# A change to a kernel

A Trainium2 kernel in raw Bass. Each change is traced through the code before it is run; then its result is given, and at the end why.

## The inputs

From the reference program:

~~~python
D_MODEL = 1024
BATCH = 1
SEQ = 512
DEPTH = 1
DEC_BATCH = 8
DEC_SEQ = 16
PAST_LEN = 256
CHUNK = 64
N_META = 16
META_CHUNK = -1
Q_BLOCK = 128
D_CONV = D_MODEL
CONV_W = 3
N_HEADS = 8
D_QK = 64
D_V = 2 * D_QK
D_ATTN = N_HEADS * D_V
PROJ_SIZES = (D_CONV, D_CONV, D_CONV, N_HEADS * 2 * D_QK, N_HEADS * 2 * D_QK, D_ATTN, D_MODEL, D_MODEL)
PROJ_SPLITS = (D_CONV, 2 * D_CONV, 3 * D_CONV, 3 * D_CONV + N_HEADS * 2 * D_QK, 3 * D_CONV + N_HEADS * 4 * D_QK, 3 * D_CONV + N_HEADS * 4 * D_QK + D_ATTN, 3 * D_CONV + N_HEADS * 4 * D_QK + D_ATTN + D_MODEL)
D_PROJ = 3 * D_CONV + N_HEADS * 4 * D_QK + D_ATTN + 2 * D_MODEL
N_GROUPS = 4
EXP_PER_GROUP = 8
N_EXPERTS = N_GROUPS * EXP_PER_GROUP
TOP_K_INNER = 2
D_EXPERT = D_MODEL // 4
ALPHA = (2.0 * DEPTH) ** 0.25
BETA = (8.0 * DEPTH) ** -0.25
LN_EPS = 1e-5
RMS_EPS = 1e-5
kernel_name = 'hybrid_conv_diffattn_hmoe_stream_step'
_drawn_inputs = setup_inputs
def setup_inputs(seed: int = 0) -> dict:
    key = jax.random.key(seed)
    ks = jax.random.split(key, 24)
    nrm = jax.random.normal
    f32 = jnp.float32
    return {
        'x_prompt': nrm(ks[0], (BATCH, SEQ, D_MODEL), f32),
        'x_sample': nrm(ks[1], (DEC_BATCH, DEC_SEQ, D_MODEL), f32),
        'cache_k': nrm(ks[2], (DEPTH, DEC_BATCH, N_META + PAST_LEN, N_HEADS, 2 * D_QK), f32),
        'cache_v': nrm(ks[3], (DEPTH, DEC_BATCH, N_META + PAST_LEN, N_HEADS, D_V), f32),
        'state_conv': nrm(ks[4], (DEPTH, DEC_BATCH, CONV_W - 1, D_CONV), f32),
        'meta_tokens': nrm(ks[5], (N_META, D_MODEL), f32),
        'w_in': nrm(ks[6], (DEPTH, D_MODEL, D_PROJ), f32) * D_MODEL ** -0.5,
        'conv_w': nrm(ks[7], (DEPTH, CONV_W, D_CONV), f32) * CONV_W ** -0.5,
        'lambda_qk': nrm(ks[8], (DEPTH, 4, D_QK), f32) * 0.1,
        'subln_g': 1.0 + 0.02 * nrm(ks[9], (DEPTH, D_V), f32),
        'w_branch': nrm(ks[10], (DEPTH, 2, D_CONV, D_MODEL), f32) * D_CONV ** -0.5,
        'w_out': nrm(ks[11], (DEPTH, D_MODEL, D_MODEL), f32) * (D_MODEL ** -0.5 * BETA),
        'ln1_g': 1.0 + 0.02 * nrm(ks[12], (DEPTH, D_MODEL), f32),
        'ln1_b': 0.02 * nrm(ks[13], (DEPTH, D_MODEL), f32),
        'w_group': nrm(ks[14], (DEPTH, D_MODEL, N_GROUPS), f32) * D_MODEL ** -0.5,
        'b_group': 0.01 * nrm(ks[15], (DEPTH, N_GROUPS), f32),
        'w_router': nrm(ks[16], (DEPTH, D_MODEL, N_EXPERTS), f32) * D_MODEL ** -0.5,
        'b_router': 0.01 * nrm(ks[17], (DEPTH, N_EXPERTS), f32),
        'w_gate_up': nrm(ks[18], (DEPTH, N_EXPERTS, D_MODEL, 2 * D_EXPERT), f32) * D_MODEL ** -0.5,
        'w_down': nrm(ks[19], (DEPTH, N_EXPERTS, D_EXPERT, D_MODEL), f32) * (D_EXPERT ** -0.5 * BETA),
        'ln2_g': 1.0 + 0.02 * nrm(ks[20], (DEPTH, D_MODEL), f32),
        'ln2_b': 0.02 * nrm(ks[21], (DEPTH, D_MODEL), f32),
    }
def setup_inputs(seed=0):
    import zlib
    import numpy as np
    out = dict(_drawn_inputs(seed))
    spreads = {}
    factors = {'subln_g': 6.148, 'b_group': 174.034, 'b_router': 8.0, 'ln2_g': 25.573, 'ln2_b': 23.831}
    for name, (base, spread) in spreads.items():
        noise = np.random.default_rng([zlib.crc32(name.encode()), seed]).standard_normal(out[name].shape)
        drawn = base * np.exp(spread * noise) if base else spread * noise
        out[name] = jnp.asarray(drawn.astype(out[name].dtype))
    for name, factor in factors.items():
        out[name] = (out[name] * factor).astype(out[name].dtype)
    return out
~~~

## The kernel

This version passes the check below. Parts that the changes do not touch are left out, as marked.

~~~python
from contextlib import ExitStack
import concourse.bass as bass
import numpy as np
from concourse import mybir
F32 = mybir.dt.float32
F32R = mybir.dt.float32r
U32 = mybir.dt.uint32
I32 = mybir.dt.int32
ALU = mybir.AluOpType
ACT = mybir.ActivationFunctionType
AX = mybir.AxisListType
P = 128
D = 1024
KT = D // P
META, SEQ, STREAMS, NEW, PAST = 16, 512, 8, 16, 256
SAMPLE = STREAMS * NEW
T = META + SEQ + SAMPLE
TOK = SEQ + SAMPLE
HALF = T // 2
TB = TOK // P
# ... lines 21 to 26 left out
ALPHA = 2.0 ** 0.25
EPS = 1e-5
SCALE = 64 ** -0.5
MASKED = -1e30
EXPERTS, PER_GROUP, GROUPS = 32, 8, 4
DE = 256
SPARE = (2 * TOK) // (P + 1)
BLOCKS = EXPERTS + SPARE
ROUND = 1.5 * 2 ** 23
NONE = 1 << 15
COL = {"h": 0, "bg": D, "cg": 2 * D, "q": 3 * D, "k": 4 * D, "v": 5 * D, "gc": 6 * D, "ga": 7 * D}
UNITS = ["h", "cg", "bg", "gc", "ga", "k", "v", "q"]
NU = len(UNITS)
C_ID, C_SPREAD, C_MASK, C_UPPER = 0, 128, 384, 640
C_GROUP, C_EXPERT, C_BLOCK, C_FIRST, C_SIGN, C_TOKEN, C_COLUMN = 768, 800, 832, 848, 880, 881, 892
# ... lines 42 to 64 left out
def slab(nc, ctx, name, floats):
    base = (nc.sbuf_base + 31) // 32 * 32
    ctx.enter_context(nc.sbuf_tensor(name, [P, floats], F32))
    return lambda name, shape, dt, at: nc.alloc_sbuf_tensor_at(name, shape, dt, offset=base + 4 * at)
def project_and_attend(nc, d, keep):
    with ExitStack() as ctx:
        sb = lambda name, shape, dt=F32: ctx.enter_context(nc.sbuf_tensor(name, shape, dt))
        pb = lambda name, shape: ctx.enter_context(nc.psum_tensor(name, shape, F32))
        sem = lambda name: ctx.enter_context(nc.semaphore(name))
        yc, ya, const = keep["yc"], keep["ya"], keep["const"]
# ... lines 75 to 114 left out
        ident = const[:, C_ID:C_ID + P]
# ... lines 116 to 129 left out
        exp_done = [s["exp_done0"], s["exp_done1"]]
# ... lines 131 to 152 left out
        def columns(u, half):
            first, w = (0, HALF) if UNITS[u] in ("h", "cg", "k", "v") else (META, TOK // 2)
# ... lines 155 to 217 left out
        def _(pe):
# ... lines 219 to 251 left out
            def unit(i, u, attend):
                n = NU * i + u
                pe.wait_ge(s["split_lo"], n + 1)
                first = u == 0 and not attend
# ... lines 256 to 303 left out
            def turn_cache(i, f):
                if f % 2 == 0:
                    bank, full, free, n = bank_t, "t_full", "t_free", fill_t(i, f // 2)
                else:
                    bank, full, free, n = bank_o, "o_full", "o_free", fill_o(i, f // 2) + 1
# ... lines 309 to 437 left out
        def _(act):
# ... lines 439 to 519 left out
            def take_rows(i, n):
                if n == 0:
                    wait(act, s["kv_stored"], 96 * i)
                rows = (k_rows, v_rows)[n]
# ... lines 524 to 530 left out
                which = "kv"[n]
# ... lines 532 to 633 left out
        def _(v):
# ... lines 635 to 775 left out
            def split_head(k):
                v.wait_ge(s["ya_hi_done"], k + 1)
                v.tensor_tensor(ya_lo[:, k], ya[:, k], ya_hi[:, k].bitcast(F32), ALU.subtract).then_inc(s["ya_lo_done"], 1)
            def evict_branch(br, m, par):
                n = BRANCH[br] + m
                v.wait_ge(s["gate_ready"], KT * br + m + 1)
                for half in range(2):
# ... lines 783 to 785 left out
                    v.tensor_tensor(to, bank_u[half][:, 0:TOK // 2], gate[:, par, cols], ALU.mult).then_inc(evicted[half], 1)
            def norm_and_evict(i):
                n = BRANCH[0] + NU - 1
                v.wait_ge(s["o_free"], fill_o(i, O_NORM) + 2)
                for half in range(2):
# ... lines 791 to 794 left out
                    v.tensor_tensor(one(yc, NU - 1, cols), bank_u[half][:, 0:TOK // 2], gate[:, (NU - 1) % 2, cols], ALU.mult).then_inc(evicted[half], 1)
# ... lines 796 to 853 left out
            def second_branch(q, par, end):
# ... lines 855 to 859 left out
                if end:
                    v.wait_ge(s["gate_ready"], 2 * KT)
                    for half in range(2):
                        cols = slice(TOK // 2 * half, TOK // 2 * (half + 1))
                        v.wait_ge(s["half_done"], 2 * (BRANCH[1] + m) + half + 1)
                        v.tensor_tensor(gated[:, cols], bank_u[half][:, 0:TOK // 2], gate[:, par, cols], ALU.mult).then_inc(evicted[half], 1)
                        v.drain()
                        v.tensor_tensor(one(yc, m, cols), gated[:, cols], one(yc, m, cols), ALU.add).then_inc(s["merged_done"], 1)
# ... lines 868 to 872 left out
                v.tensor_tensor(one(yc, m), gated, one(yc, m), ALU.add).then_inc(s["merged_done"], 1)
                v.wait_ge(s["merged_hi"], m + 1)
                v.tensor_tensor(one(x_lo, m), one(yc, m), one(x_hi, m).bitcast(F32), ALU.subtract)
            turns(v, body, second_branch)
def route(nc, d, keep):
    with ExitStack() as ctx:
# ... lines 879 to 884 stand in the diff
        w_raw = [keep["w_out_raw"][:, k, :] for k in range(2)]
        w_raw += keep["w_out_late"] + [up[:, 2 * k:2 * k + 2, :].rearrange("p a n -> p (a n)") for k in range(3)]
        w_hi, w_lo = (keep[n][:].rearrange("p (k n) -> p k n", n=D) for n in ("w_hi_space", "w_lo_space"))
        x_rows = sb("rx_rows", [P, 2, D])
        free = keep["ya"][:].rearrange("p k t -> p (k t)")
        pre, hT = free[:, 0:2 * D].rearrange("p (b n) -> p b n", n=D), free[:, 2 * D:3 * D].rearrange("p (k c) -> p k c", k=KT)
        ln_g, ln_b = free[:, 3 * D:4 * D], free[:, 4 * D:5 * D]
        w_router, b_router = sb("w_router_sb", [P, KT, 36]), sb("b_router_sb", [P, 36])
        stats, mv, scratch, eps = sb("stats", [P, 12]), sb("mv", [P, 2]), sb("scratch1", [P, 4]), sb("eps1", [P, 1])
        logits = sb("logits", [P, EXPERTS])
        group8, top8, idx8 = sb("group8", [P, 8]), sb("top8", [P, 8]), sb("idx8", [P, 8], U32)
        group_f, picks = sb("group_f", [P, 1]), sb("picks", [P, TB, 2])
        masked, both = sb("masked", [P, EXPERTS]), sb("both", [P, TB, EXPERTS])
# ... lines 898 to 908 stand in the diff
        bank_table = bank[1][0]
        tile_logits = lambda b: bank_l[:, 64 * b:64 * b + 36] if b < TB - 1 else bank_h[0][:, 0:36]
        w_loaded, rows_in = keep["w_out_in"], keep["rows_in"]
        x_loaded, h_stored = ([sem(f"{n}{x}") for x in range(2)] for n in ("x_loaded", "h_stored"))
        small_in, split_hi, split_lo, out_done, taken = (sem(n) for n in ("small_in", "split_hi", "split_lo", "out_done", "taken"))
        var_ready, root_done, h_ready, h_turned, h_taken, logits_done, logits_taken = (sem(n) for n in (
# ... lines 915 to 921 stand in the diff
                sp.dma_start(w_raw[k], d["w_out"][0, P * k:P * (k + 1), :]).then_inc(w_loaded[k], 16)
            for k in range(2, 4):
                sp.dma_start(x_rows[:, k - 2], d["x_prompt"][0, P * (k - 2):P * (k - 1), :]).then_inc(x_loaded[k - 2], 16)
            sp.dma_start(column[:], d["const"][:, C_COLUMN:C_END]).then_inc(small_in, 16)
            sp.dma_start(ln_g, d["ln1_g"].to_broadcast((P, D))).then_inc(small_in, 16)
            sp.dma_start(ln_b, d["ln1_b"].to_broadcast((P, D))).then_inc(small_in, 16)
# ... lines 928 to 936 left out
            for b in range(2, TB):
                src = d["x_prompt"][0, P * b:P * (b + 1), :] if b < QB else d["x_sample"].rearrange("s q d -> (s q) d")
                sp.wait_ge(taken, b - 1)
# ... lines 940 to 942 left out
                sp.dma_start(d["h_rows"][P * b:P * (b + 1), :], h[:, b, :]).then_inc(h_stored[b % 2], 16)
# ... lines 944 to 949 stand in the diff
            def out_rows(b):
                wait(pe, taken, b - 1)
                for k in range(KT):
                    if k == 6 and b > 0:
                        turn_h(b - 1)
                    rows = slice(P * b, P * (b + 1))
# ... lines 956 to 982 left out
            def prefix(b):
                pe.wait_ge(both_ready, b + 1)
                pe.matmul(bank_c[:, EXPERTS * b:EXPERTS * (b + 1)], const[:, C_UPPER:C_UPPER + P], both[:, b, :],
                          start=(b == 0), stop=True, skip_group_check=True)
                out = bank_c[:, EXPERTS * (b + 1):EXPERTS * (TB + 1)].rearrange("p (t e) -> p t e", e=EXPERTS)
                pe.matmul(out, ones[:], both[:, b:b + 1, :].to_broadcast((P, TB - b, EXPERTS)),
                          start=False, stop=True, skip_group_check=True).then_inc(prefixed, 1)
            def table(b):
                pe.wait_ge(placed, 2 * (b + 1))
# ... lines 992 to 1001 stand in the diff
            for b in range(TB):
                out_rows(b)
# ... lines 1004 to 1009 left out
            pe.wait_ge(taken, TB - 1)
# ... lines 1011 to 1015 left out
            keep_busy(5)
            prefix(TB - 2)
            table(2)
            keep_busy(6)
            prefix(TB - 1)
# ... lines 1021 to 1027 stand in the diff
                act.wait_ge(w_loaded[k], 16)
                act.copy(w_hi[:, k], w_raw[k]).then_inc(split_hi, 1)
            up_raw, down_raw, (up_hi, _), (down_hi, _) = keep["up_raw"][0], keep["down_raw"][0], keep["up_parts"], keep["down_parts"]
            def split_up(x):
                act.copy(up_hi[:, 2 * x:2 * x + 2, :], up_raw[:, 2 * x:2 * x + 2, :]).then_inc(keep["up_hi_done"], 1)
            act.wait_ge(consts_done, 1)
            for b in range(TB):
# ... lines 1035 to 1039 left out
                act.wait_ge(var_ready, b + 1)
                act.activation(scratch[:, 0:1], mv[:, 1:2], ACT.Sqrt, bias=eps[:, 0:1], scale=1.0).then_inc(root_done, 1)
                for half in range(2):
                    act.wait_ge(h_turned, 2 * b + half + 1)
                    wait(act, logits_done, b)
                    act.copy(hT[:, 4 * half:4 * half + 4, :], bank_h[half][:].rearrange("p (k c) -> p k c", k=4)).then_inc(h_taken, 1)
# ... lines 1046 to 1048 left out
            for x in range(2):
                act.copy(down_hi[:, 0, x, :], down_raw[:, x, :]).then_inc(keep["down_hi_done"], 1)
# ... lines 1051 to 1069 stand in the diff
            g.wait_ge(out_done, TB)
            g.memset(keep["rows"][:], 0.0)
# ... lines 1072 to 1074 left out
            g.wait_ge(token_ready, 1)
            for j in range(2):
                g.indirect_dma_start(out=keep["rows"][:, j, :], out_offset=None, in_=d["h_rows"],
                                     in_offset=bass.IndirectOffsetOnAxis(ap=token[:, j:j + 1], axis=0),
                                     bounds_check=TOK - 1, oob_is_err=False).then_inc(rows_in[j], 16)
        def vector(v):
            for k in range(KT):
                v.wait_ge(split_hi, k + 1)
                v.tensor_tensor(w_lo[:, k], w_raw[k], w_hi[:, k].bitcast(F32), ALU.subtract).then_inc(split_lo, 1)
# ... lines 1084 to 1091 stand in the diff
            def norm(b):
                v.wait_ge(out_done, b + 1)
                v.wait_ge(x_loaded[b % 2], 16 * (b // 2 + 1))
                p = pre[:, b % 2, :]
                for strip, cols in enumerate(halves):
                    last = v.scalar_tensor_tensor(p[:, cols], x_rows[:, b % 2, cols], ALPHA, bank[b % 2][strip][:], ALU.mult, ALU.add)
                last.then_inc(taken, 1)
# ... lines 1099 to 1102 left out
                v.bn_aggr(mv[:], stats[:]).then_inc(var_ready, 1)
# ... lines 1104 to 1106 left out
                v.wait_ge(root_done, b + 1)
                v.reciprocal(scratch[:, 1:2], scratch[:, 0:1])
                v.drain()
                for cols in halves:
                    v.scalar_tensor_tensor(h[:, b, cols], p[:, cols], scratch[:, 1:2], ln_b[:, cols], ALU.mult, ALU.add).then_inc(h_ready, 1)
            def pick(b):
                v.wait_ge(logits_done, b + 1)
                v.tensor_tensor(group8[:, 0:GROUPS], tile_logits(b)[:, 0:GROUPS], b_router[:, 0:GROUPS], ALU.add)
                v.tensor_tensor(logits[:], tile_logits(b)[:, GROUPS:GROUPS + EXPERTS], b_router[:, GROUPS:GROUPS + EXPERTS], ALU.add).then_inc(logits_taken, 1)
# ... lines 1116 to 1130 left out
                v.tensor_tensor(shifted[:, b, 4:5], top8[:, 1:2], top8[:, 0:1], ALU.subtract).then_inc(shifted_ready, 1)
                v.drain()
                v.tensor_copy(picks[:, b, :], idx8[:, 0:2]).then_inc(picked, 1)
# ... lines 1134 to 1137 left out
                v.tensor_tensor(both[:, b, :], hot[:, 0, b, :], hot[:, 1, b, :], ALU.add).then_inc(both_ready, 1)
            def select(b0, b1):
# ... lines 1140 to 1146 left out
                for b in range(b0, b1):
                    for x in range(2):
                        v.tensor_scalar(place[:, b, x, :], column[:], rank[:, x, b:b + 1], None, ALU.is_equal).then_inc(placed, 1)
# ... lines 1150 to 1153 left out
                    select(b - 2, b - 1)
                pick(b - 1)
# ... lines 1156 to 1179 stand in the diff
                            const[0:1, C_FIRST + 1:C_FIRST + TB].rearrange("p (a x) -> p a x", a=1).to_broadcast((1, EXPERTS, TB - 1)), ALU.is_gt)
            v.drain()
            v.tensor_reduce(spare_f[:], above_count[:], AX.XY, ALU.add)
            v.drain()
            v.tensor_copy(eid[:, SPARE:SPARE + 1], spare_f[:]).then_inc(keep["spare_counted"], 1)
            (up_hi, up_lo) = keep["up_parts"]
            for x in range(3):
# ... lines 1187 to 1192 stand in the diff
        sb = lambda name, shape, dt=F32: ctx.enter_context(nc.sbuf_tensor(name, shape, dt))
        sem = lambda name: keep["sem"]("e_" + name)
        const, eid = keep["const"], keep["eid"]
        ident = const[:, C_ID:C_ID + P]
        up_raw, down_raw, (up_hi, up_lo), (down_hi, down_lo) = keep["up_raw"], keep["down_raw"], keep["up_parts"], keep["down_parts"]
        rows, y_rows = keep["rows"], keep["y_rows"]
# ... lines 1199 to 1205 stand in the diff
        rows_in, y_stored = keep["rows_in"], two("y_stored")
        up_in, down_in, up_hi_done, up_lo_done, down_hi_done, down_lo_done = (
            keep[n] for n in ("up_in", "down_in", "up_hi_done", "up_lo_done", "down_hi_done", "down_lo_done"))
        (up_used, down_used, x_turned, x_hi_done, x_lo_done,
         silu_done, act_done, a_turned, a_hi_done, a_lo_done, y_taken) = (sem(n) for n in (
             "up_used", "down_used", "x_turned",
             "x_hi_done", "x_lo_done", "silu_done", "act_done", "a_turned", "a_hi_done", "a_lo_done", "y_taken"))
        spare_laid, spare_table, spare_ready = (sem(n) for n in ("spare_laid", "spare_table", "spare_ready"))
# ... lines 1214 to 1224 left out
        hot, over, column = keep["hot"], keep["over"], keep["column"]
        free = y_rows[:].rearrange("p a n -> p (a n)")
        cut = lambda at, n: free[:, at:at + n]
        place = cut(0, 2 * TB * P).rearrange("p (n b c) -> p n b c", n=2, c=P)
        of_spare = cut(1280, 4 * TB * SPARE).rearrange("p (n b x) -> p n b x", n=2, b=TB)
        extra, ends, starts, zeros = (cut(1460 + EXPERTS * x, EXPERTS) for x in range(4))
        rank, first, lap, row, none = (cut(1588 + 10 * x, 10).rearrange("p (n b) -> p n b", n=2) for x in range(5))
        ids = cut(1638, 2 * TB).rearrange("p (n b) -> p n b", n=2)
        empty = cut(1648, 2 * SPARE)
# ... lines 1234 to 1237 left out
        def all_blocks(eng, stretch, lay_out_spare):
            eng.wait_ge(keep["spare_counted"], 1)
# ... lines 1240 to 1244 left out
        def sync(sp):
# ... lines 1246 to 1260 left out
            def stretch(j0, j1):
                keep["spare"] = j0 > 0
                run(sp, body, j0, j1)
                sp.wait_ge(y_stored[0], 16 * ((j1 + 1) // 2))
                sp.wait_ge(y_stored[1], 16 * (j1 // 2))
            all_blocks(sp, stretch, lambda: sp.wait_ge(spare_ready, 1))
        def gpsimd(g):
            def gather(j):
                wait(g, x_turned, 2 * (j - 1))
                g.indirect_dma_start(out=rows[:, j % 2, :], out_offset=None, in_=d["h_rows"],
                                     in_offset=bass.IndirectOffsetOnAxis(ap=token[:, j:j + 1], axis=0),
# ... lines 1272 to 1280 stand in the diff
                for j in range(j0, j1):
                    if j + 3 < j1:
# ... lines 1283 to 1286 left out
                g.wait_ge(y_stored[0], 16 * ((j1 + 1) // 2))
                g.wait_ge(y_stored[1], 16 * (j1 // 2))
            all_blocks(g, stretch, lambda: g.wait_ge(spare_ready, 1))
        def tensor(pe):
            def turn_rows(j, n, par):
                pe.wait_ge(rows_in[par], 16 * (n + 1))
# ... lines 1293 to 1309 left out
            def turn_act(j):
                pe.wait_ge(act_done, j + 1)
                wait(pe, a_lo_done, j)
                for k in range(2):
                    last = pe.transpose(bank_a[:, P * k:P * (k + 1)], act_rows[:, P * k:P * (k + 1)], ident)
                last.then_inc(a_turned, 1)
# ... lines 1316 to 1321 stand in the diff
                        cols = slice(512 * strip, 512 * (strip + 1))
                        pe.matmul(bank_d[:, cols], aT_hi[:, k, :], down_hi[:, par, k, cols], start=(k == 0), stop=False)
                        pe.matmul(bank_d[:, cols], aT_hi[:, k, :], down_lo[:, par, k, cols], start=False, stop=False)
                        last = pe.matmul(bank_d[:, cols], aT_lo[:, k, :], down_hi[:, par, k, cols], start=False, stop=(k == 1))
# ... lines 1326 to 1333 left out
            def stretch(j0, j1):
# ... lines 1335 to 1338 left out
                if j0 == 0:
                    keep["keep_busy"](4)
                if j0 == 0:
                    for j in range(j1):
                        body(j, j // 2, j % 2, j == 0, j1 - 1 - j)
                else:
# ... lines 1345 to 1353 stand in the diff
                    for n in range(2):
                        last = pe.matmul(bank_x[0][:, 0:2 * SPARE], place[:, n, b, :], of_spare[:, n, b, :],
# ... lines 1356 to 1358 left out
        def scalar(act):
            def split_up(j, n, par, parts=range(4)):
                act.wait_ge(up_in[par], 16 * (n + 1))
                for x in parts:
                    wait(act, up_used, 4 * j - 3 + x)
                    act.copy(up_hi[:, 2 * x:2 * x + 2, :], up_raw[par][:, 2 * x:2 * x + 2, :]).then_inc(up_hi_done, 1)
            def split_down(j, n, par):
                act.wait_ge(down_in[par], 16 * (n + 1))
                for x in range(2):
                    wait(act, down_used, 2 * j - 3 + x)
                    act.copy(down_hi[:, par, x, :], down_raw[par][:, x, :]).then_inc(down_hi_done, 1)
            def take_rows(j, par):
                for half in range(2):
                    act.wait_ge(x_turned, 2 * j + half + 1)
                    act.copy(xT_hi[:, par, 4 * half:4 * half + 4, :], bank_x[half][:].rearrange("p (k c) -> p k c", k=4)).then_inc(x_hi_done, 1)
# ... lines 1374 to 1380 stand in the diff
                if left > 0:
                    split_up(j + 1, n + 1 if par else n, 1 - par, range(3))
# ... lines 1383 to 1392 left out
                act.copy(aT_hi[:], bank_a[:, 0:2 * P].rearrange("p (k c) -> p k c", k=2)).then_inc(a_hi_done, 1)
# ... lines 1394 to 1401 left out
        def vector(v):
            def split_up(j, par, parts=range(4)):
                for x in parts:
                    v.wait_ge(up_hi_done, 4 * j + x + 1)
                    s = slice(2 * x, 2 * x + 2)
                    v.tensor_tensor(up_lo[:, s, :], up_raw[par][:, s, :], up_hi[:, s, :].bitcast(F32), ALU.subtract).then_inc(up_lo_done, 1)
            def take_rows(j, par):
                for half in range(2):
                    v.wait_ge(x_hi_done, 2 * j + half + 1)
                    s = slice(4 * half, 4 * half + 4)
                    v.tensor_tensor(xT_lo[:, par, s, :], bank_x[half][:].rearrange("p (k c) -> p k c", k=4), xT_hi[:, par, s, :].bitcast(F32),
                                    ALU.subtract).then_inc(x_lo_done, 1)
            def body(j, n, par, first, left):
                for x in range(2):
                    v.wait_ge(down_hi_done, 2 * j + x + 1)
                    v.tensor_tensor(down_lo[:, par, x, :], down_raw[par][:, x, :], down_hi[:, par, x, :].bitcast(F32), ALU.subtract).then_inc(down_lo_done, 1)
# ... lines 1418 to 1427 left out
                v.tensor_tensor(aT_lo[:], bank_a[:, 0:2 * P].rearrange("p (k c) -> p k c", k=2), aT_hi[:].bitcast(F32), ALU.subtract).then_inc(a_lo_done, 1)
# ... lines 1429 to 1436 left out
            def lay_out_spare():
                for par in range(2):
                    v.wait_ge(y_stored[par], 16 * (EXPERTS // 2))
# ... lines 1440 to 1462 left out
                v.scalar_tensor_tensor(row, lap, -float(P), rank, ALU.mult, ALU.add)
                v.scalar_tensor_tensor(first, lap, -1.0, first, ALU.add, ALU.add)
                v.drain()
                v.tensor_tensor(row, row, none, ALU.add)
                v.drain()
# ... lines 1468 to 1476 stand in the diff
                                const[0:1, C_BLOCK:C_BLOCK + SPARE].rearrange("p (j a) -> p j a", a=1).to_broadcast((1, SPARE, EXPERTS)), ALU.is_le)
                v.drain()
                v.tensor_reduce(eid_f[0:1], compare[0:1], AX.X, ALU.add)
                v.drain()
                v.tensor_scalar(eid_f[0:1], eid_f[0:1], float(EXPERTS - 1), None, ALU.min)
                v.drain()
                v.tensor_copy(eid[:, 0:SPARE], eid_f[0:1])
                v.wait_ge(spare_table, 1)
# ... lines 1485 to 1491 stand in the diff
        return {"sync": sync, "tensor": tensor, "scalar": scalar, "gpsimd": gpsimd, "vector": vector}
def combine(nc, d, keep):
# ... lines 1494 to 1564 stand in the diff
                if b < LAST:
                    v.sem_inc(scaled, 1)
                else:
                    for cols in halves:
                        v.scalar_tensor_tensor(y[:, cols], y[:, cols], scratch[:, b, 1:2], ln_b[:, cols], ALU.mult, ALU.add).then_inc(last_ready, 1)
# ... lines 1570 to 1574 left out
def program(nc, d):
    with ExitStack() as ctx:
        sb = lambda name, shape, dt=F32: ctx.enter_context(nc.sbuf_tensor(name, shape, dt))
        x_place = slab(nc, ctx, "x_slab", 2 * KT * T)
# ... lines 1579 to 1589 stand in the diff
            keep[name] = [sem(f"{name}{x}") for x in range(count)]
        for name in ("up_hi_done", "up_lo_done", "down_hi_done", "down_lo_done"):
            keep[name] = sem(name)
# ... lines 1593 to 1602 stand in the diff
        banks = ctx.enter_context(nc.psum_tensor("banks", [P, 8 * 512], F32))
        keep["ps"] = lambda x, n=1: banks[:, 512 * x:512 * (x + n)]
        keep["rows_in"] = [sem("rows_in0"), sem("rows_in1")]
        with nc.sbuf_tensor("hot", [P, 2, TB, EXPERTS], F32) as hot, nc.sbuf_tensor("over", [P, TB + 1, EXPERTS], F32) as over, \
                nc.sbuf_tensor("column", [P, P], F32) as column, \
                nc.sbuf_tensor("first_up", [P, KT, 512], F32) as up, nc.sbuf_tensor("first_down", [P, 2, D], F32) as down, \
                nc.sbuf_tensor("w_hi_space", [P, KT * D], F32R) as w_hi, nc.sbuf_tensor("w_lo_space", [P, KT * D], F32R) as w_lo:
# ... lines 1610 to 1658 left out
~~~

## The check

Each version is built for the chip and then run in the instruction-level simulator with its race detector on. The run must end, and the outputs must be finite and agree with the reference within bounds. A version can fail by a data race, a semaphore race, a deadlock, NaN or inf, wrong values, a read of memory that it has not written, or a refusal by the build. The simulator fills memory that was never written with NaN and refuses most reads of bytes that still belong to an earlier tile.

## Change 1, to the kernel above

~~~diff
--- before.py
+++ after.py
@@ -879,6 +879,7 @@
         sb = lambda name, shape, dt=F32: ctx.enter_context(nc.sbuf_tensor(name, shape, dt))
         sem = lambda name: keep["sem"]("r_" + name)
         m_hi, m_lo, const, h = keep["x_hi"], keep["x_lo"], keep["const"], keep["h"]
+        row_weight = keep["row_weight"]
         eid, hot, over, expd, weights, soft = keep["eid"], keep["hot"], keep["over"], keep["expd"], keep["weights"], keep["soft"]
         ident = const[:, C_ID:C_ID + P]
         up, down = keep["up_raw"][0], keep["down_raw"][0]
@@ -898,11 +899,11 @@
         shifted = sb("shifted", [P, TB, 8])
         ones = sb("ones1", [P, P])
         above_count, spare_f = sb("above_count", [1, EXPERTS, TB - 1]), sb("spare_f", [1, 1])
-        column, choice_id = keep["column"], sb("choice_id", [P, 2 * TB])
+        column, token_id = keep["column"], sb("token_id", [P, TB])
         work, rank = sb("work", [P, 2, 2, EXPERTS]), sb("rank", [P, 2, TB])
-        place, of_block = sb("place", [P, TB, 2, P]), sb("of_block", [P, TB, 2, 2 * EXPERTS])
-        empty = sb("empty", [P, 2 * EXPERTS])
-        choice, token = keep["choice"], keep["token"]
+        place, of_block, of_weight = sb("place", [P, TB, 2, P]), sb("of_block", [P, TB, 2, EXPERTS]), sb("of_weight", [P, TB, 2, EXPERTS])
+        empty = sb("empty", [P, EXPERTS])
+        token = keep["token"]
         ps = keep["ps"]
         bank = [[ps(0), ps(1)], [ps(6), ps(5)]]
         bank_h, bank_l, bank_c = [ps(2), ps(3)], ps(4), ps(7)
@@ -915,7 +916,8 @@
             "var_ready", "root_done", "h_ready", "h_turned", "h_taken", "logits_done", "logits_taken"))
         picked, shifted_ready, both_ready, prefixed, blocks_placed, placed, table_done, token_ready, consts_done = (sem(n) for n in (
             "picked", "shifted_ready", "both_ready", "prefixed", "blocks_placed", "placed", "table_done", "token_ready", "consts_done"))
-        exp_done, weights_ready = sem("exp_done"), sem("weights_ready")
+        exp_done, weights_ready, weights_laid, weights_turned = (sem(n) for n in (
+            "exp_done", "weights_ready", "weights_laid", "weights_turned"))
         SMALL = 16 * 7
         def sync(sp):
             for k in range(5, KT):
@@ -944,6 +946,8 @@
             sp.wait_ge(h_ready, 2 * TB)
             sp.dma_start(d["h_rows"][P * (TB - 1):TOK, :], h[:, TB - 1, :]).then_inc(h_stored[(TB - 1) % 2], 16)
             load_expert(1)
+            for b in range(TB):
+                sp.dma_start(d["f_rows"][P * b:P * (b + 1), :], h[:, b, :]).then_inc(keep["f_stored"], 16)
             sp.dma_start(keep["ln2_g"], d["ln2_g"].to_broadcast((P, D))).then_inc(keep["ln2_in"], 16)
             sp.dma_start(keep["ln2_b"], d["ln2_b"].to_broadcast((P, D))).then_inc(keep["ln2_in"], 16)
         def tensor(pe):
@@ -992,10 +996,18 @@
                 if b < TB - 1:
                     pe.wait_ge(blocks_placed, b + 1)
                 for n in range(2):
-                    last = pe.matmul(bank_table[:, 0:2 * EXPERTS], place[:, b, n, :], of_block[:, b, n, :],
+                    last = pe.matmul(bank_table[:, 0:EXPERTS], place[:, b, n, :], of_block[:, b, n, :],
                                      start=(b == 0 and n == 0), stop=(b == TB - 1 and n == 1))
                 if b == TB - 1:
                     last.then_inc(table_done, 1)
+            def weight_table():
+                pe.wait_ge(weights_laid, 1)
+                pe.wait_ge(token_ready, 1)
+                for b in range(TB):
+                    for n in range(2):
+                        last = pe.matmul(bank_table[:, 0:EXPERTS], place[:, b, n, :], of_weight[:, b, n, :],
+                                         start=(b == 0 and n == 0), stop=(b == TB - 1 and n == 1))
+                last.then_inc(weights_turned, 1)
             def keep_busy(n):
                 for _ in range(n):
                     pe.matmul(ps(5), w_lo[:, KT - 1, 0:P], w_lo[:, KT - 1, 0:512], start=True, stop=True)
@@ -1021,7 +1033,9 @@
             keep_busy(4)
             table(TB - 2)
             table(TB - 1)
-            keep_busy(22)
+            keep_busy(11)
+            weight_table()
+            keep_busy(3)
             keep["keep_busy"] = keep_busy
         def scalar(act):
             for k in range(KT):
@@ -1051,19 +1065,17 @@
             act.wait_ge(shifted_ready, TB)
             act.activation(expd[:], shifted[:], ACT.Exp).then_inc(exp_done, 1)
             act.wait_ge(weights_ready, 1)
-            act.activation(keep["diag_alpha"], ident, ACT.Copy, scale=ALPHA)
             for b in range(TB):
                 for n in range(2):
-                    last = act.activation(keep["diag"][:, b, n, :], ident, ACT.Copy, scale=weights[:, n, b:b + 1])
-            last.then_inc(keep["diag_ready"], 1)
+                    last = act.activation(of_weight[:, b, n, :], hot[:, n, b, :], ACT.Copy, scale=weights[:, n, b:b + 1])
+            last.then_inc(weights_laid, 1)
             act.activation(scratch[:, 2:3], scratch[:, 0:1], ACT.Silu)
         def gpsimd(g):
             def blocks(b):
                 g.wait_ge(picked, b + 1)
                 for n in range(2):
-                    for x, which in enumerate((TB * n + b, b)):
-                        last = g.tensor_scalar(of_block[:, b, n, EXPERTS * x:EXPERTS * (x + 1)], const[:, C_EXPERT:C_EXPERT + EXPERTS],
-                                               picks[:, b, n:n + 1], choice_id[:, which:which + 1], ALU.is_equal, ALU.mult)
+                    last = g.tensor_scalar(of_block[:, b, n, :], const[:, C_EXPERT:C_EXPERT + EXPERTS],
+                                           picks[:, b, n:n + 1], token_id[:, b:b + 1], ALU.is_equal, ALU.mult)
                 last.then_inc(blocks_placed, 1)
             for b in range(TB - 2):
                 blocks(b)
@@ -1084,8 +1096,8 @@
             v.memset(ones[:], 1.0)
             v.memset(group8[:], MASKED)
             v.memset(shifted[:], 0.0)
-            v.tensor_scalar(choice_id[:], const[:, C_TOKEN:C_TOKEN + 2 * TB], 1.0, None, ALU.add)
-            v.memset(keep["eps2"], EPS)
+            v.tensor_scalar(token_id[:], const[:, C_TOKEN:C_TOKEN + TB], 1.0, None, ALU.add)
+            v.memset(keep["eps2"], EPS / ALPHA ** 2)
             v.memset(eps[:], EPS).then_inc(consts_done, 1)
             v.wait_ge(small_in, SMALL)
             halves = [slice(512 * x, 512 * (x + 1)) for x in range(2)]
@@ -1156,24 +1168,22 @@
             pick(TB - 1)
             b = TB - 1
             for n in range(2):
-                for x, which in enumerate((TB * n + b, b)):
-                    v.tensor_scalar(of_block[:, b, n, EXPERTS * x:EXPERTS * (x + 1)], const[:, C_EXPERT:C_EXPERT + EXPERTS],
-                                    picks[:, b, n:n + 1], choice_id[:, which:which + 1], ALU.is_equal, ALU.mult)
+                v.tensor_scalar(of_block[:, b, n, :], const[:, C_EXPERT:C_EXPERT + EXPERTS],
+                                picks[:, b, n:n + 1], token_id[:, b:b + 1], ALU.is_equal, ALU.mult)
             select(TB - 2, TB)
             v.wait_ge(exp_done, 1)
             v.tensor_reduce(soft[:, 0, :], expd[:, :, 0:GROUPS], AX.X, ALU.add)
             v.tensor_scalar(soft[:, 1, :], expd[:, :, 4], 1.0, None, ALU.add)
             v.drain()
-            v.tensor_tensor(soft[:, 2, :], soft[:, 0, :], soft[:, 1, :], ALU.mult)
+            v.scalar_tensor_tensor(soft[:, 2, :], soft[:, 0, :], ALPHA, soft[:, 1, :], ALU.mult, ALU.mult)
             v.drain()
             v.reciprocal(weights[:, 0, :], soft[:, 2, :])
             v.drain()
             v.tensor_tensor(weights[:, 1, :], weights[:, 0, :], expd[:, :, 4], ALU.mult).then_inc(weights_ready, 1)
             v.wait_ge(table_done, 1)
-            v.tensor_scalar(empty[:], bank_table[:, 0:2 * EXPERTS], 0.0, float(NONE), ALU.is_equal, ALU.mult)
+            v.tensor_scalar(empty[:], bank_table[:, 0:EXPERTS], 0.0, float(NONE), ALU.is_equal, ALU.mult)
             v.drain()
-            v.scalar_tensor_tensor(token[:, 0:EXPERTS], bank_table[:, EXPERTS:2 * EXPERTS], -1.0, empty[:, EXPERTS:2 * EXPERTS], ALU.add, ALU.add).then_inc(token_ready, 1)
-            v.scalar_tensor_tensor(choice[:, 0:EXPERTS], bank_table[:, 0:EXPERTS], -1.0, empty[:, 0:EXPERTS], ALU.add, ALU.add)
+            v.scalar_tensor_tensor(token[:, 0:EXPERTS], bank_table[:, 0:EXPERTS], -1.0, empty[:], ALU.add, ALU.add).then_inc(token_ready, 1)
             v.tensor_copy(over[:], bank_c[:, 0:EXPERTS * (TB + 1)].rearrange("p (b e) -> p b e", e=EXPERTS))
             v.drain()
             v.tensor_tensor(above_count[:], over[0:1, TB:TB + 1, :].rearrange("p a e -> p e a").to_broadcast((1, EXPERTS, TB - 1)),
@@ -1187,6 +1197,8 @@
                 t = slice(2 * x, 2 * x + 2)
                 v.wait_ge(keep["up_hi_done"], x + 1)
                 v.tensor_tensor(up_lo[:, t, :], keep["up_raw"][0][:, t, :], up_hi[:, t, :].bitcast(F32), ALU.subtract).then_inc(keep["up_lo_done"], 1)
+            v.wait_ge(weights_turned, 1)
+            v.tensor_copy(row_weight[:, 0:EXPERTS], bank_table[:, 0:EXPERTS]).then_inc(keep["row_weight_ready"], 1)
         return {"sync": sync, "tensor": tensor, "scalar": scalar, "gpsimd": gpsimd, "vector": vector}
 def run_experts(nc, d, keep):
     with ExitStack() as ctx:
@@ -1199,7 +1211,7 @@
         xT_hi, xT_lo = sb("xT_hi", [P, 2, KT, P], F32R), sb("xT_lo", [P, 2, KT, P], F32R)
         silu, act_rows = sb("silu", [P, DE]), sb("act_rows", [P, DE])
         aT_hi, aT_lo = sb("aT_hi", [P, 2, P], F32R), sb("aT_lo", [P, 2, P], F32R)
-        choice, token = keep["choice"], keep["token"]
+        token, row_weight, weights = keep["token"], keep["row_weight"], keep["weights"]
         ps = keep["ps"]
         bank_g, bank_x, bank_a, bank_d = [ps(0), ps(1)], [ps(2), ps(3)], ps(4), ps(6, 2)
         two = lambda n: [sem(n + "0"), sem(n + "1")]
@@ -1272,9 +1284,13 @@
                                      bounds_check=TOK - 1, oob_is_err=False).then_inc(rows_in[j % 2], 16)
             def scatter(j):
                 g.wait_ge(y_taken, j + 1)
-                g.indirect_dma_start(out=d["y_choice"], out_offset=bass.IndirectOffsetOnAxis(ap=choice[:, j:j + 1], axis=0),
+                if j == 0:
+                    g.wait_ge(keep["f_stored"], 16 * TB)
+                else:
+                    g.wait_ge(y_stored[(j - 1) % 2], 16 * ((j + 1) // 2))
+                g.indirect_dma_start(out=d["f_rows"], out_offset=bass.IndirectOffsetOnAxis(ap=token[:, j:j + 1], axis=0),
                                      in_=y_rows[:, j % 2, :], in_offset=None,
-                                     bounds_check=2 * TOK - 1, oob_is_err=False).then_inc(y_stored[j % 2], 16)
+                                     bounds_check=TOK - 1, oob_is_err=False, compute_op=ALU.add).then_inc(y_stored[j % 2], 16)
             def stretch(j0, j1):
                 for j in range(j0 if j0 else 2, j0 + 3):
                     gather(j)
@@ -1316,6 +1332,8 @@
             def down(j, par):
                 pe.wait_ge(a_lo_done, j + 1)
                 wait(pe, y_taken, j)
+                if isinstance(j, int) and j == 0:
+                    pe.wait_ge(keep["row_weight_ready"], 1)
                 for k in range(2):
                     pe.wait_ge(down_lo_done, 2 * j + k + 1)
                     for strip in range(2):
@@ -1345,9 +1363,6 @@
                     run(pe, body, j0, j1)
                 down(j1 - 1, (j1 - 1) % 2)
                 pe.wait_ge(y_taken, j1)
-                pe.wait_ge(keep["diag_ready"], 1)
-                for b in range(4):
-                    keep["residual"](pe, b)
             def lay_out_spare():
                 pe.wait_ge(spare_laid, 1)
                 for b in range(TB):
@@ -1374,7 +1389,9 @@
             def store(j, par, n):
                 act.wait_ge(down_used, 2 * j + 2)
                 wait(act, y_stored[par], 16 * n)
-                act.copy(y_rows[:, par, :], bank_d[:]).then_inc(y_taken, 1)
+                if isinstance(j, int) and j == 0:
+                    act.wait_ge(keep["row_weight_ready"], 1)
+                act.activation(y_rows[:, par, :], bank_d[:], ACT.Copy, scale=row_weight[:, bass.ds(j, 1)]).then_inc(y_taken, 1)
             def body(j, n, par, first, left):
                 if not isinstance(j, int) or j > 0:
                     split_down(j, n, par)
@@ -1468,9 +1485,9 @@
                 for b in range(TB):
                     for n in range(2):
                         v.tensor_scalar(place[:, n, b, :], column[:], row[:, n, b:b + 1], None, ALU.is_equal)
-                        for x, which in enumerate((n, 0)):
+                        for x, value in enumerate((weights[:, n, b:b + 1], ids[:, 0, b:b + 1])):
                             v.tensor_scalar(of_spare[:, n, b, SPARE * x:SPARE * (x + 1)], const[:, C_BLOCK:C_BLOCK + SPARE],
-                                            first[:, n, b:b + 1], ids[:, which, b:b + 1], ALU.is_equal, ALU.mult)
+                                            first[:, n, b:b + 1], value, ALU.is_equal, ALU.mult)
                 v.drain()
                 v.sem_inc(spare_laid, 1)
                 v.tensor_tensor(compare[0:1], ends[0:1].rearrange("p (a e) -> p a e", a=1).to_broadcast((1, SPARE, EXPERTS)),
@@ -1485,7 +1502,7 @@
                 v.tensor_scalar(empty, bank_x[0][:, 0:2 * SPARE], 0.0, float(NONE), ALU.is_equal, ALU.mult)
                 v.drain()
                 v.scalar_tensor_tensor(token[:, EXPERTS:BLOCKS], bank_x[0][:, SPARE:2 * SPARE], -1.0, empty[:, SPARE:2 * SPARE], ALU.add, ALU.add)
-                v.scalar_tensor_tensor(choice[:, EXPERTS:BLOCKS], bank_x[0][:, 0:SPARE], -1.0, empty[:, 0:SPARE], ALU.add, ALU.add)
+                v.tensor_copy(row_weight[:, EXPERTS:BLOCKS], bank_x[0][:, 0:SPARE])
                 v.drain()
                 v.sem_inc(spare_ready, 2)
             all_blocks(v, stretch, lay_out_spare)
@@ -1494,71 +1511,55 @@
     with ExitStack() as ctx:
         sb = lambda name, shape, dt=F32: ctx.enter_context(nc.sbuf_tensor(name, shape, dt))
         sem = lambda name: keep["sem"]("c_" + name)
-        h = keep["h"]
         ln_g, ln_b, small_in = keep["ln2_g"], keep["ln2_b"], keep["ln2_in"]
-        diag, diag_alpha = keep["diag"], keep["diag_alpha"]
         stats, mv, scratch, eps = keep["stats2"], keep["mv2"], keep["scratch2"], keep["eps2"]
-        picked = sb("picked", [P, TB, 2, D])
-        bank_y = [keep["ps"](2 * x, 2) for x in range(4)]
-        picked_in = [[sem(f"picked_in{b}{n}") for n in range(2)] for b in range(TB)]
-        summed, var_ready, root_done, taken, scaled, rescaled, y_ready, last_ready, y_stored = (sem(n) for n in (
-            "summed", "var_ready", "root_done", "taken", "scaled", "rescaled", "y_ready", "last_ready", "y_stored"))
+        rows, out = sb("sum_rows", [P, TB, D]), sb("out_rows", [P, TB, D])
+        rows_in = [sem(f"rows_in{b}") for b in range(TB)]
+        var_ready, root_done, scaled, rescaled, y_ready, last_ready, y_stored = (sem(n) for n in (
+            "var_ready", "root_done", "scaled", "rescaled", "y_ready", "last_ready", "y_stored"))
         halves = [slice(512 * x, 512 * (x + 1)) for x in range(2)]
         LAST = TB - 1
         def sync(sp):
             for b in range(TB):
-                for n in range(2):
-                    sp.dma_start(picked[:, b, n, :], d["y_choice"][TOK * n + P * b:TOK * n + P * (b + 1), :]).then_inc(picked_in[b][n], 16)
+                sp.dma_start(rows[:, b, :], d["f_rows"][P * b:P * (b + 1), :]).then_inc(rows_in[b], 16)
             for b in range(LAST):
                 sp.wait_ge(y_ready, b + 1)
-                sp.dma_start(d["y_prompt"][0, P * b:P * (b + 1), :], picked[:, b, 0, :]).then_inc(y_stored, 16)
+                sp.dma_start(d["y_prompt"][0, P * b:P * (b + 1), :], out[:, b, :]).then_inc(y_stored, 16)
             for x, cols in enumerate(halves):
                 sp.wait_ge(last_ready, x + 1)
-                sp.dma_start(d["y_sample"].rearrange("s q d -> (s q) d")[:, cols], picked[:, LAST, 0, cols]).then_inc(y_stored, 16)
+                sp.dma_start(d["y_sample"].rearrange("s q d -> (s q) d")[:, cols], out[:, LAST, cols]).then_inc(y_stored, 16)
             sp.wait_ge(y_stored, 16 * (TB + 1))
-        def residual(pe, b):
-            for cols in halves:
-                pe.matmul(bank_y[b % 4][:, cols], diag_alpha, h[:, b, cols], start=True, stop=True, skip_group_check=True)
-        keep["residual"] = residual
         def tensor(pe):
-            for b in range(TB):
-                if b >= 4:
-                    pe.wait_ge(taken, b - 3)
-                    residual(pe, b)
-                for x, cols in enumerate(halves):
-                    for n in range(2):
-                        pe.wait_ge(picked_in[b][n], 16)
-                        last = pe.matmul(bank_y[b % 4][:, cols], diag[:, b, n, :], picked[:, b, n, cols], start=False, stop=(n == 1), skip_group_check=True)
-                    last.then_inc(summed, 1)
+            pass
         def scalar(act):
             for b in range(TB):
                 act.wait_ge(var_ready, b + 1)
                 act.activation(scratch[:, b, 0:1], mv[:, b, 1:2], ACT.Sqrt, bias=eps, scale=1.0).then_inc(root_done, 1)
                 if b < LAST:
                     act.wait_ge(scaled, b + 1)
-                    y = picked[:, b, 0, :]
+                    y = out[:, b, :]
                     act.activation(y, y, ACT.Copy, scale=scratch[:, b, 1:2]).then_inc(rescaled, 1)
         def gpsimd(g):
             g.wait_ge(small_in, 32)
             for b in range(LAST):
-                y = picked[:, b, 0, :]
+                y = out[:, b, :]
                 g.wait_ge(rescaled, b + 1)
                 g.tensor_tensor(y, y, ln_b, ALU.add).then_inc(y_ready, 1)
         def vector(v):
             def sums(b):
+                v.wait_ge(rows_in[b], 16)
                 for x, cols in enumerate(halves):
-                    v.wait_ge(summed, 2 * b + x + 1)
-                    v.bn_stats(stats[:, b, 6 * x:6 * x + 6], bank_y[b % 4][:, cols])
+                    v.bn_stats(stats[:, b, 6 * x:6 * x + 6], rows[:, b, cols])
                 v.drain()
                 v.bn_aggr(mv[:, b, :], stats[:, b, :]).then_inc(var_ready, 1)
                 v.drain()
             def center(b):
-                y = picked[:, b, 0, :]
+                y = out[:, b, :]
                 if b < LAST:
-                    v.scalar_tensor_tensor(y, bank_y[b % 4], mv[:, b, 0:1], ln_g, ALU.subtract, ALU.mult).then_inc(taken, 1)
+                    v.scalar_tensor_tensor(y, rows[:, b, :], mv[:, b, 0:1], ln_g, ALU.subtract, ALU.mult)
                 else:
                     for cols in halves:
-                        v.scalar_tensor_tensor(y[:, cols], bank_y[b % 4][:, cols], mv[:, b, 0:1], ln_g[:, cols], ALU.subtract, ALU.mult)
+                        v.scalar_tensor_tensor(y[:, cols], rows[:, b, cols], mv[:, b, 0:1], ln_g[:, cols], ALU.subtract, ALU.mult)
                 v.wait_ge(root_done, b + 1)
                 v.reciprocal(scratch[:, b, 1:2], scratch[:, b, 0:1])
                 v.drain()
@@ -1579,11 +1580,11 @@
         x_hi, x_lo = x_place("x_hi", [P, KT, T], F32R, 0), x_place("x_lo", [P, KT, T], F32R, KT * T)
         keep = {"x_hi": x_hi, "x_lo": x_lo, "const": sb("const_sb", [P, C_COLUMN]), "yc": sb("yc", [P, KT, TOK]), "ya": sb("ya", [P, KT, TOK]),
                 "weights": sb("weights", [P, 2, TB]), "soft": sb("soft", [P, 3, TB]), "expd": sb("expd", [P, TB, 8]), "eid": sb("eid", [1, SPARE + 1], I32),
-                "choice": sb("choice", [P, BLOCKS], U32), "token": sb("token", [P, BLOCKS], U32)}
+                "row_weight": sb("row_weight", [P, BLOCKS]), "token": sb("token", [P, BLOCKS], U32)}
         keep["h"] = keep["yc"][:].rearrange("p k t -> p (k t)").rearrange("p (b n) -> p b n", n=D)
         d["gates"] = nc.dram_tensor("gates", [2, KT, P, TOK], F32).ap()
         d["h_rows"] = nc.dram_tensor("h_rows", [TOK, D], F32).ap()
-        d["y_choice"] = nc.dram_tensor("y_choice", [2 * TOK, D], F32).ap()
+        d["f_rows"] = nc.dram_tensor("f_rows", [TOK, D], F32).ap()
         sem = lambda name: ctx.enter_context(nc.semaphore(name))
         keep["w_out_raw"] = sb("w_out_raw", [P, 2, D])
         for name, count in (("w_out_in", KT), ("up_in", 2), ("down_in", 2)):
@@ -1593,10 +1594,8 @@
         free = keep["ya"][:].rearrange("p k t -> p (k t)")
         keep["w_out_late"] = [free[:, D * k:D * (k + 1)] for k in range(3)]
         keep.update(ln2_g=free[:, 0:D], ln2_b=free[:, D:2 * D], ln2_in=sem("ln2_in"))
-        late = free[:, 3 * D:5 * D]
         small = sb("small2", [P, TB * 18 + 1])
-        keep.update(diag=late[:, 0:2 * TB * P].rearrange("p (b n c) -> p b n c", b=TB, n=2), diag_alpha=late[:, 2 * TB * P:2 * TB * P + P],
-                    diag_ready=sem("diag_ready"), spare_counted=sem("spare_counted"), sem=sem,
+        keep.update(f_stored=sem("f_stored"), row_weight_ready=sem("row_weight_ready"), spare_counted=sem("spare_counted"), sem=sem,
                     stats2=small[:, 0:12 * TB].rearrange("p (b x) -> p b x", b=TB), mv2=small[:, 12 * TB:14 * TB].rearrange("p (b x) -> p b x", b=TB),
                     scratch2=small[:, 14 * TB:18 * TB].rearrange("p (b x) -> p b x", b=TB), eps2=small[:, 18 * TB:18 * TB + 1])
         project_and_attend(nc, d, keep)
~~~

### Trace

1. The diff in order.
 - route names: `row_weight` comes in and `choice` goes; `choice_id` becomes `token_id` [P,5]; `of_block` halves to [P,5,2,32], and `of_weight` is new at the same size.
 - route semaphores: `weights_laid`, `weights_turned`.
 - sync: five `f_rows` stores from `h`, on `f_stored`.
 - tensor: `table` narrows to 32 columns; `weight_table` writes bank 6 again; `keep_busy` 22 becomes 11+3.
 - scalar: the diagonals are replaced by `of_weight`.
 - gpsimd and vector: token ids only; `eps2`, the ALPHA factor, a single read into `token`, and a copy into `row_weight`.
 - experts: the scatter accumulates into `f_rows`; new waits on `row_weight_ready`; `store` scales by row; the residual goes; the spare layout carries weights.
 - combine: `rows`, `out` and `rows_in[b]` replace `picked`, the PSUM sums and `picked_in`.
 - program: buffers and the DRAM tensor are swapped.

2. Arithmetic. The old result normalised ALPHA·h + Σ w·y with EPS. Now `soft[:, 2, :]` is ALPHA·s0·s1, so both weights are w/ALPHA; the second is the first times `expd`, so it inherits the factor. The sum is h + Σ(w/ALPHA)·y, the old sum over ALPHA. Its variance is the old one over ALPHA², and `EPS / ALPHA ** 2` matches. The normalised value is identical apart from rounding.

3. Token table. `of_block` holds (expert equal)·(token+1), with `token_id[:, b:b+1]` from `C_TOKEN` columns 0..4. The old second half used `which = b`, the same column. `token` is the table minus 1 plus NONE for empties: an empty row gives 32767, above TOK-1 = 639, and is skipped. Widths agree: `bank_table[:, 0:EXPERTS]`, `empty` [P,32], `token[:, 0:EXPERTS]`.

4. Weight table. `of_weight[:, b, n, :]` is `hot[:, n, b, :]` times `weights[:, n, b:b+1]`, and `place[:, b, n, :]` is the one-hot of rank. The product sets row r of expert e to its weight, in the same row that the token table uses. ACT reads `hot` and `weights` after `weights_ready`, which Vector increments on the last write of `weights`, behind drains that follow the `hot` writes. `place` was awaited through `placed` in `table(b)`.

5. Bank 6. Does the second table overwrite the first before it is read? `weight_table` waits for `token_ready`, attached to the `token` instruction, now the last reader of `bank_table`; the later `choice` read is gone. `start` is true only at b=0, n=0, so the bits clear once and nine matmuls accumulate. Vector copies after `weights_turned`. The next writer is `down(0)` into `ps(6, 2)`, which waits for `row_weight_ready`. The `keep_busy(3)` between uses `ps(5)`. Bank 7 was copied to `over` before `row_weight_ready` on Vector, so the same wait covers it. No collision.

6. Can the new waits form a cycle? Vector waits for `weights_turned` after three `up_lo` parts. PE reaches that increment after `weights_laid` and `token_ready`; ACT gives the first after `weights_ready`; Vector gives both before its wait. The `up_hi_done` counts come from ACT's splits, not from PE's experts. `down(0)` then waits for Vector's copy, which needs no expert work. No cycle in the printed lines.

7. Memory lifetime. Route's ExitStack closes, so expert buffers may reuse `place` and `of_weight`, which PE now reads later. ACT's `xT_hi` write waits for `x_turned`, issued by PE after `weight_table`; the Trainium skill states that matmuls complete in program order. Vector's `xT_lo` follows `x_hi_done`, and Vector has already waited for `weights_turned` before its first expert write. `gather(2)` waits for `x_turned` 2. The SP loads of `body` are left out.

8. `f_rows` initial store. SP issues it after `h_ready` 2·TB, so all of `h` is written. Five DMAs add 16 each; `scatter(0)` waits for 80, the total, so no partial completions can satisfy it. `h` stays in `yc`, which no printed expert line writes.

9. Accumulating scatters. The skill warns that an accumulate loses another write to the same bytes in flight, and that repeated indices in one DMA lose additions.
 - Within one block there is one expert, and a token's two picks are distinct experts, so indices are unique except the skipped 32767.
 - Between blocks: j=1 waits y_stored[0] ≥ 16; j=2 waits y_stored[1] ≥ 16; j=3 waits y_stored[0] ≥ 32, after scatters 0 and 2; j=31 waits y_stored[0] ≥ 256; j=32 waits y_stored[1] ≥ 256, sixteen odd scatters; j=40 waits y_stored[1] ≥ 320, the odd scatters up to 39.
 Each wait equals the total issued on that semaphore, so every earlier scatter has landed. The queue is Pool, which the skill requires for accumulate, and the dtype is fp32 on both sides.

10. `store`. ACT scales `bank_d` rows by `row_weight[:, bass.ds(j, 1)]`, a [P,1] fp32 pointer. Block j has its rows on partitions, so the scale is per row. Column j < 32 is written before `row_weight_ready`. Does skipping the wait for j > 0 matter? ACT passed it at j=0, and its stream is in order. Whether the spare loop passes a register as j depends on `run`, which is left out; a dynamic slice is the form for that case. SBUF is a legal place for the scale.

11. Spare blocks. Columns 32..40 are written by `v.tensor_copy(row_weight[:, EXPERTS:BLOCKS], ...)` before the drain and `sem_inc(spare_ready, 2)`. ACT's own wait, if any, is left out. The chain is g waits `spare_ready`, gathers 32, PE waits `rows_in[0]` ≥ 16·17 (the first stretch gives only 16·16), then `down_used`, then ACT. That orders it. `of_spare` columns 0..8 carry weights and 9..17 carry `ids[:, 0, b:b+1]`, the token half as before. Both pointer scalars are fp32. `empty` is read only at SPARE:2·SPARE.

12. Combine. SP reads `f_rows` after both `y_stored` totals. Each `rows_in[b]` has one DMA and a wait of 16. `sums` reads two 512-column halves; `center` reads `rows` and `ln_g`, both from partition 0, so the start-quadrant hazard is absent. `out` is first written by Vector after `rows_in[b]`, itself after all scatters, so reused expert bytes are free. `scaled` is raised after a drain behind the `out` write. The removed `taken` and `summed` had only the removed PE users. Output stores: four plus two halves, 96 = 16·(TB+1).

13. Space. `sum_rows` plus `out_rows` is 2·5·1024·4 = 40960 bytes, exactly `picked`. `of_block` plus `of_weight` is 640 floats, the old `of_block`. `row_weight` equals `choice`. No growth.

14. No fault is found. The riskiest new access is the read-modify-write of `f_rows`, closed by `g.wait_ge(y_stored[(j - 1) % 2], 16 * ((j + 1) // 2))` together with the `f_stored` wait. A remaining doubt is how the builder takes a register-indexed scale pointer. The forecast is a pass.

Verdict before the run: it passes the check (chance of passing: 86 in 100).

### Result

The version passed the check. It also gave the right result on a Trainium2 chip.

## Why change 1 passed

A near version failed with a data race:

~~~text
PsumBankConflict: PSUM bank conflict (core 0): PE WRITE(banks) and the earlier DVE READ(banks) both use PSUM bank 6, partitions 0-31, and nothing orders them: the earlier instruction is DVE instruction #988 and engine PE is only synchronized with DVE instructions through #987.
[cut]
~~~

From that version to this one:

~~~diff
--- before.py
+++ after.py
@@ -917,6 +917,6 @@
         picked, shifted_ready, both_ready, prefixed, blocks_placed, placed, table_done, token_ready, consts_done = (sem(n) for n in (
             "picked", "shifted_ready", "both_ready", "prefixed", "blocks_placed", "placed", "table_done", "token_ready", "consts_done"))
-        exp_done, weights_ready, weights_laid, token_taken, weights_turned = (sem(n) for n in (
-            "exp_done", "weights_ready", "weights_laid", "token_taken", "weights_turned"))
+        exp_done, weights_ready, weights_laid, weights_turned = (sem(n) for n in (
+            "exp_done", "weights_ready", "weights_laid", "weights_turned"))
         SMALL = 16 * 7
         def sync(sp):
@@ -1003,5 +1003,5 @@
             def weight_table():
                 pe.wait_ge(weights_laid, 1)
-                pe.wait_ge(token_taken, 1)
+                pe.wait_ge(token_ready, 1)
                 for b in range(TB):
                     for n in range(2):
@@ -1185,5 +1185,4 @@
             v.drain()
             v.scalar_tensor_tensor(token[:, 0:EXPERTS], bank_table[:, 0:EXPERTS], -1.0, empty[:], ALU.add, ALU.add).then_inc(token_ready, 1)
-            v.sem_inc(token_taken, 1)
             v.tensor_copy(over[:], bank_c[:, 0:EXPERTS * (TB + 1)].rearrange("p (b e) -> p b e", e=EXPERTS))
             v.drain()
~~~

The easiest place to break is bank 6. `weight_table` writes `bank_table[:, 0:EXPERTS]` a second time, while Vector must still read the first table from it to build `token`. The order rests on `.then_inc(token_ready, 1)`, attached to the `scalar_tensor_tensor` that makes the last read, and on `pe.wait_ge(token_ready, 1)` before the ten matmuls.

The near version waited on `token_taken`, raised by a separate `v.sem_inc(token_taken, 1)` after that read, with no drain between. The PSUM page supplies the rule: a sequencer-only increment waits for earlier instructions to be dispatched, not completed, so the increment belongs on the reading instruction or behind a drain. One printed drain stands before the read and the next comes only after the `sem_inc` and the `over` copy, so neither covers the read when the increment fires.

The message agrees: the conflicting DVE READ is #988, and PE is synchronized only through #987. Instruction #988 is likely the `token` instruction and #987 likely the `tensor_scalar` into `empty` before it; the message does not name the source lines. On a chip such an overlap would be a bank collision, which the PSUM page describes as an error with wrong data; the near version's chip behaviour is not run.

After the second table, `row_weight_ready` is attached to Vector's `tensor_copy`, which keeps `down(0)` off bank 6.

The trace in hindsight. The forecast was right. Step 5 decided it: it saw that `token_ready` is attached to the last reader of `bank_table`. It did not say that attachment, rather than position in the stream, is what makes the wait sound, and step 14 ranked the `f_rows` accumulation as riskier.

Step 12 is false in "The removed `taken` and `summed` had only the removed PE users": Vector waited on `summed` in `sums` and incremented `taken` in `center`. The `summed` wait is replaced by `v.wait_ge(rows_in[b], 16)`.

Steps 7, 10 and 11 leaned partly on left-out lines: SP's expert loads, `run`, and ACT's spare wait. The passing result settles the doubt over the register-indexed scale for the simulator, and the correct chip result supports it there.

To carry over. When a PSUM bank is rewritten after a Vector read and TensorE waits on a semaphore that Vector raises for it, check that the semaphore is incremented by that reading instruction itself or a later Vector compute instruction, or after a wait or an explicit drain that covers the read. A bare `sem_inc` placed after the read does not show that the read has finished.
